# Transformer block: indexed and differential attention, gating, and a SwiGLU feed-forward

A Trainium2 kernel in Tile, and a series of changes to it. Each change is traced through the code, then its result is given.

The kernel records every instruction as an `Op` in `Order`, which derives dependencies from the buffers and keys that each one reads and writes; `issue` then emits the ops in the planned order. Weight units are loaded, split into a high and a low part by `split` or `split_o`, and consumed by `three`, which adds three TensorE products per term in a PSUM `Bank`. Attention heads, key selection, gates and up-projections are recorded in the order of `PROG`, with ScalarE, VectorE and GpSimd between the matmuls. The second feed-forward product forms sums of blocks in `fz`, `fy`, `fn` and `fm` for the first `2 * NP` hidden blocks and multiplies the rest directly. Buffers share slots by tag, and a slot passes on when all ops of its buffer are done.

## The inputs

The reference program's inputs, by name, type and shape:

~~~text
x: float32 [1, 512, 1024]
c: float32 [1, 1024]
w_ada: float32 [1, 1024, 6144]
b_ada: float32 [1, 6144]
norm1_g: float32 [1, 1024]
w_in: float32 [1, 1024, 5444]
qn_a: float32 [1, 64]
kn_a: float32 [1, 64]
qn_b: float32 [1, 64]
kn_b: float32 [1, 64]
lam_q1: float32 [1, 64]
lam_k1: float32 [1, 64]
lam_q2: float32 [1, 64]
lam_k2: float32 [1, 64]
subln_g: float32 [1, 128]
w_up_a: float32 [1, 512, 1024]
w_up_b: float32 [1, 512, 1024]
w_o: float32 [1, 1024, 1024]
norm2_g: float32 [1, 1024]
w_ff1: float32 [1, 1024, 2816]
w_ff3: float32 [1, 1024, 2816]
w_ff2: float32 [1, 2816, 1024]
~~~

## The kernel

This version passes the check below. Parts that the changes do not touch are left out, as marked.

~~~python
import heapq
from contextlib import ExitStack, contextmanager
import numpy as np
import concourse.bass as bass
import concourse.tile as tile
from concourse import bass_isa, mybir
from concourse._compat import with_exitstack
F32 = mybir.dt.float32
BF16 = mybir.dt.bfloat16
F32R = mybir.dt.float32r
AF = mybir.ActivationFunctionType
ALU = mybir.AluOpType
AX = mybir.AxisListType
P = 128
S = 512
D = 1024
DFF = 2816
NB = 4
EPS = 1e-6
LAMBDA_INIT = 0.2
MASKED = -3.0e38
TAKEN = -3.4e38
BIG = 1.0e30
A_SLOPE = [2.0 ** -(h + 1) for h in range(8)]
B_SLOPE = [2.0 ** -(2 * (h + 1)) for h in range(4)]
C_T, C_SC, N_CST = 0, 512, 520
V_BS, V_BH, V_G1, V_BS2, V_BH2, V_G2, V_QA, V_KA, V_QB, V_KB, V_SUB, V_CC, V_EYE = 0, 8, 16, 24, 32, 40, 48, 49, 50, 51, 52, 53, 61
N_VEC = 61 + P
QUADS = ["qb0", "kb0", "vb0", "qb1", "kb1", "vb1", "qa0", "ka0", "va0", "qa1", "ka1", "va1"]
QCOL = {"qa": 0, "ka": 512, "va": 1024, "qb": 1536, "kb": 2048, "vb": 2560}
PROG = """scores s8 g0 qb1 vb0 B1 vb1 B0 g3 qa0 g13 g12 kb1 ka0 s9 s8 s9 B2 va0 s99 s8 qa1 g10 B3 g8 ka1 A2 A0 A3 va1
A1 l2 A4 A6 l2 g2 g9 g5 A5 l2 A7 u0 g1 l2 u1 k1 g11 k1 g14 k1 g7 k1 g15 k1 u2 k1 u3 k1 g4 k1 g6 u4 u5 u6 u7 l99 k99"""
PROG = PROG.split()
NP, FD, FY = 9, 1, 3
def _units():
    u = [("p", k) for k in range(8)]
    for w in PROG:
        if w in QUADS:
            u += [(w, 0), (w, 1)]
        elif w[0] == "g":
            u.append(("g", int(w[1:])))
        elif w[0] == "u":
            u.append(("up", int(w[1:])))
    u += [("o", k, h) for h in range(2) for k in range(4)]
    for j in range(22):
        u += [("f1", j), ("f3", j)]
    for k in range(NP):
        u += [("fe", k), ("fo", k)]
    for k in range(NP):
        u += [("go", k), ("gt", k)]
    u += [("f2", j) for j in range(2 * NP, 22)]
    return u
UNITS = _units()
UIX = {u: i for i, u in enumerate(UNITS)}
# ... lines 55 to 66 left out
def _pack(inp):
    f = {k: np.asarray(v) for k, v in inp.items()}
    w_in = f["w_in"][0]
    def stat(w):
        k = w.shape[0] // P
        return w.reshape(k, P, w.shape[1]).transpose(1, 0, 2).reshape(P, -1)
    wun = np.zeros((len(UNITS), P, 1024), np.float32)
    for i, u in enumerate(UNITS):
# ... lines 75 to 83 left out
        elif u[0] == "up":
            c = slice(128 * u[1], 128 * u[1] + 128)
            w = np.concatenate([stat(f["w_up_a"][0][:, c]), stat(f["w_up_b"][0][:, c])], axis=1)
        elif u[0] == "o":
# ... lines 88 to 103 left out
    def tcol(i):
        return sec[i].T.reshape(8, P, 1024)
# ... lines 106 to 108 left out
    def col(v):
        return v.reshape(8, P).T
# ... lines 111 to 116 left out
    for c, n in ((V_QA, "qn_a"), (V_KA, "kn_a"), (V_QB, "qn_b"), (V_KB, "kn_b")):
        vec[:, c] = np.tile(f[n][0], 2)
# ... lines 119 to 132 left out
W_MOVE, L_MOVE, S_MOVE = 250, -200, -100
ON_DVE = ('f1', 'f3', 'f2', 'p', 'o', 'up') + tuple(('g', j) for j in (14, 7, 15, 4, 6))
NRAW, NW, NT = 4, 3, 36
DMA_LAG = 2000.0
PE_SLACK = 300.0
FS = 2
DUP_POOL = ('kb0', 'kb1', 'ka0')
HA = 4, 4, 4, 1
XS = (0, 1, 2)
ADA_TAG = "pt"
PC, XE, IB, H_MOVE, GT = 4, 4, 8, 40, 1
LA = 2
NS, NSX, NPT = 4, 6, 4
AI = (0, 1, 2, 3)
BI = (0, 1, 2, 3)
class Ref:
    def __init__(self, v, chain=(), key=None):
        self.v, self.chain, self.key = v, chain, key
    def _add(self, f):
        return Ref(self.v, self.chain + (f,), self.key)
    def __getitem__(self, k):
        return self._add(lambda t: t[k])
    def rearrange(self, p, **kw):
        return self._add(lambda t: t.rearrange(p, **kw))
    def spread(self, shape, axis=None):
        if axis is None:
            return self._add(lambda t: t.to_broadcast(shape))
        return self._add(lambda t: t.unsqueeze(axis).to_broadcast(shape))
    def r(self):
        return self._add(lambda t: t.bitcast(F32R))
    def half(self):
        return self._add(lambda t: t.bitcast(BF16))
    def k(self, key):
        return Ref(self.v, self.chain, key)
    def get(self):
        t = self.v.real()
        for f in self.chain:
            t = f(t)
        return t
class Buf(Ref):
    def __init__(self, pool, tag, shape, name):
        super().__init__(self)
        self.pool, self.tag, self.shape, self.name = pool, tag, shape, name
        self.tile = None
        self.writes, self.reads, self.left = {}, {}, 0
    def real(self):
        if self.tile is None:
            self.tile = self.pool.tile(self.shape, F32, name=self.name, tag=self.tag)
        return self.tile
def _hits(table, key):
    if key is None:
        return [o for l in table.values() for o in l]
    if isinstance(key, frozenset):
        return [o for k in key for o in table.get(k, [])] + table.get(None, [])
    return table.get(key, []) + table.get(None, [])
class Op:
    __slots__ = ("eng", "cost", "fn", "need", "then", "bufs", "new", "prio", "ready", "end", "lat", "start", "last", "seq", "table", "port")
class Order:
    HOP, FREE = 70.0, 200.0
    HOPS = {("PE", "PE"): 0, ("PE", "ACT"): 197, ("PE", "DVE"): 196, ("ACT", "ACT"): 153, ("ACT", "DVE"): 131, ("ACT", "PE"): 230,
            ("ACT", "POOL"): 159, ("DVE", "DVE"): 127, ("DVE", "ACT"): 128, ("DVE", "PE"): 256, ("DVE", "POOL"): 155,
            ("POOL", "DVE"): 60, ("POOL", "POOL"): 100, ("POOL", "PE"): 200, ("POOL", "ACT"): 100}
    BANKS = "mm", "sb", "tb"
    FIFO = ("raw", "whi", "wlo", "h", "m", "sx", "pt", "sb")
    def __init__(self):
        self.ops, self.shift = [], 0
    def op(self, eng, cost, fn, r=(), w=(), lat=0.0, also=(), after=(), table=None, port=False):
        o = Op()
        o.eng, o.cost, o.fn, o.lat = eng, cost, fn, lat
        o.prio = len(self.ops) + self.shift
        o.then, o.ready, o.end, o.last, o.seq = [], 0.0, None, None, len(self.ops)
        o.table, o.port = table, port
        deps, bufs = set(after), {}
        for x in r:
            deps.update(_hits(x.v.writes, x.key))
            if x.v.tag in self.BANKS:
                deps.update(d for d in _hits(x.v.reads, x.key) if d.eng != eng)
            bufs[id(x.v)] = x.v
        for x in w:
            deps.update(_hits(x.v.writes, x.key))
            deps.update(_hits(x.v.reads, x.key))
            bufs[id(x.v)] = x.v
        for x in r:
            for k in x.key if isinstance(x.key, frozenset) else (x.key,):
                x.v.reads.setdefault(k, []).append(o)
        for x in w:
            if x.key is None:
                x.v.writes, x.v.reads = {None: [o]}, {}
            else:
                for k in x.key if isinstance(x.key, frozenset) else (x.key,):
                    x.v.writes[k] = [o]
                    x.v.reads.pop(k, None)
        deps.discard(o)
        o.need = len(deps)
        for d in deps:
            d.then.append(o)
        for x in also:
            bufs[id(x)] = x
        o.bufs = list(bufs.values())
        for b in o.bufs:
            b.left += 1
        self.ops.append(o)
        return o
    @contextmanager
    def moved(self, d):
        self.shift += d
        yield
        self.shift -= d
# ... lines 241 to 332 left out
    def issue(self, slots):
        for o in self.plan(slots)[0]:
            o.fn()
@with_exitstack
def _body(ctx: ExitStack, tc: tile.TileContext, a, out):
    nc = tc.nc
    G = Order()
    pools, slots = {}, {}
    def pool(tag, shape, bufs, space=None):
        kw = {} if space is None else {"space": space}
        pools[tag] = (ctx.enter_context(tc.tile_pool(name="p" + tag, bufs=bufs, **kw)), shape)
        slots[tag] = bufs
    def new(tag, name):
        p, shape = pools[tag]
        return Buf(p, tag, shape, name)
    def pair(tag, name):
        if tag in ("m", "pt"):
            b = new(tag, name)
            return b[:, 0:512].k(0), b[:, 512:1024].k(1)
        return new(tag, name), new(tag, name)
    cpool = ctx.enter_context(tc.tile_pool(name="const", bufs=1))
    def const(n, name):
        return Buf(cpool, name, [P, n], name)
# ... lines 356 to 366 left out
    pool("sb", [P, 512], 2, bass.MemoryType.PSUM)
    pool("tb", [P, 512], 2, bass.MemoryType.PSUM)
    exps = []
    def g(x):
        return x.get() if isinstance(x, Ref) else x
    def refs(*xs):
        return [x for x in xs if isinstance(x, Ref)]
    def act(o, i, n, f=AF.Copy, bias=None, scale=1.0, accum=None, also=(), after=()):
        def fn():
            if f == AF.Copy and bias is None and not isinstance(scale, Ref) and scale == 1.0:
                nc.scalar.copy(g(o), g(i))
            elif f == AF.Copy and bias is None:
                nc.scalar.mul(g(o), g(i), g(scale))
            else:
                kw = {}
                if bias is not None:
                    kw["bias"] = g(bias)
                if accum is not None:
                    kw["accum_out"] = g(accum)
                nc.scalar.activation(g(o), g(i), f, scale=g(scale), **kw)
        table = f if f in (AF.Exp, AF.Sigmoid, AF.Silu) else None
        k, psum = len(refs(bias, scale, accum)), isinstance(i.v, Bank)
        op = G.op("ACT", (52 if psum else 94) + 0.833 * n + 93 * k, fn, refs(i, bias, scale), refs(o, accum), also=also,
                  after=exps if f == AF.Sigmoid else after, table=table)
        if f == AF.Exp:
            exps.append(op)
        return op
    def dve(n, fast, fn, r, w, k=0, two=()):
        G.op("DVE", 69 + (0.52 if fast else 1.04) * n + 61 * k, fn, refs(*r), refs(*w),
             port=bool(two) and not any(isinstance(x.v, Bank) for x in two))
    def sub(o, i, j, n):
        dve(n, False, lambda: nc.vector.tensor_sub(g(o), g(i), g(j)), (i, j), (o,), two=(i, j))
    def add(o, i, j, n):
        dve(n, False, lambda: nc.vector.tensor_add(g(o), g(i), g(j)), (i, j), (o,), two=(i, j))
    def mul(o, i, j, n):
        dve(n, False, lambda: nc.vector.tensor_mul(g(o), g(i), g(j)), (i, j), (o,), two=(i, j))
    def ts(o, i, s1, op0, n, s2=None, op1=None, fast=True):
        kw = {} if op1 is None else {"op1": op1}
        dve(n, fast, lambda: nc.vector.tensor_scalar(g(o), g(i), g(s1), g(s2), op0=op0, **kw), (i, s1, s2), (o,), len(refs(s1, s2)),
            (i,) if fast else ())
    def stt(o, i, s, j, op0, op1, n):
        dve(n, False, lambda: nc.vector.scalar_tensor_tensor(g(o), g(i), g(s), g(j), op0=op0, op1=op1), (i, s, j), (o,), len(refs(s)), (i, j))
    def padd(o, i, j, n):
        G.op("POOL", 147 + 2.106 * n, lambda: nc.gpsimd.tensor_add(g(o), g(i), g(j)), refs(i, j), refs(o), port=True)
    def ttr(o, i, j, scale, init, op0, op1, acc, n):
        dve(n, False, lambda: nc.vector.tensor_tensor_reduce(g(o), g(i), g(j), scale, init, op0, op1, g(acc)), (i, j), (o, acc), two=(i, j))
    def rsum(o, i, n):
        dve(n, False, lambda: nc.vector.tensor_reduce(g(o), g(i), axis=AX.X, op=ALU.add), (i,), (o,))
    def recip(o, i, n):
        dve(8 * n, False, lambda: nc.vector.reciprocal(g(o), g(i)), (i,), (o,))
    def rpow(o, i, m):
        G.op("POOL", 300 + 165 * m, lambda: nc.gpsimd.tensor_tensor(g(o), g(i), g(mhalf[:, 0:1].spread([P, m])), op=ALU.pow),
             refs(i, mhalf), refs(o))
    def rstd(ssq, n, m):
        v, r = new("sm", "v")[:, 0:m], new("sm", "r")[:, 0:m]
        if n == 1:
            ts(v, ssq, EPS, ALU.add, m)
        else:
            ts(v, ssq, 1.0 / n, ALU.mult, m, EPS, ALU.add)
        rpow(r, v, m)
        return r
    def cp(o, i, n):
        return act(o.r(), i, n)
    def sb(o, i, hi, n):
        sub(o.r(), i, hi, n)
    def psub(o, i, hi, n):
        G.op("POOL", 147 + 2.106 * n, lambda: nc.gpsimd.tensor_sub(g(o.r()), g(i), g(hi)), (i, hi), (o,), port=True)
    def dma(o, src, kb, q="SP"):
        eng = {"SP": nc.sync, "ACT": nc.scalar, "POOL": nc.gpsimd}[q]
        G.op("DMA", max(300, kb * 2.55), lambda: eng.dma_start(g(o), src), (), (o,), lat=DMA_LAG)
    class Bank(Buf):
        def __init__(self, name, tag="mm"):
            super().__init__(pools[tag][0], tag, pools[tag][1], name)
            self.count = 0
        def mm(self, ap, lhsT, rhs, n):
            i = self.count
            self.count += 1
            G.op("PE", max(107, 13.4 + n / 2.4),
                 lambda: nc.tensor.matmul(g(ap), g(lhsT.r()), g(rhs.r()), start=i == 0, stop=i == self.count - 1), refs(lhsT, rhs), (ap,))
        def three(self, ap, wh, wl, mh, ml, n):
            self.mm(ap, wh, mh, n)
            self.mm(ap, wh, ml, n)
            self.mm(ap, wl, mh, n)
        def two(self, ap, q, qs, k, kl, ks, n):
            self.mm(ap, q[:, qs], k[:, ks], n)
            self.mm(ap, q[:, qs], kl[:, ks], n)
        def tr(self, ap, in_, idt):
            G.op("PE", 109, lambda: nc.tensor.transpose(g(ap), g(in_), g(idt)), refs(in_, idt), (ap,))
    cst = const(N_CST, "cst")
    vec = const(N_VEC, "vec")
    lamv = new("s", "lamv")[:, 0:256]
    ident, ones = vec[:, V_EYE:].k("eye"), const(P, "ones")
    toep = cst[:, C_T:C_T + S]
    mhalf = const(1, "mhalf")
    dve(1, True, lambda: nc.vector.memset(g(mhalf), -0.5), (), (mhalf,))
    raws, splits, nxt = {}, {}, [0]
    def load(u):
# ... lines 464 to 475 left out
    def split(u):
        if u not in raws:
            load(u)
        if u[0] in ("fe", "go"):
            return
        if u[0] == "fo":
            e, o = raws.pop(("fe", u[1]))[0], raws.pop(u)[0]
            (e0, e1), (o0, o1) = ([x[:, 512 * h:512 * h + 512].k(h) for h in range(2)] for x in (e, o))
            sub(e1, e1, e0, 512)
            sub(o1, o1, e1, 512)
            sub(o0, o0, o1, 512)
            for v, x in ((("fe", u[1]), e), (u, o)):
                hi, lo = new("whi", "whi"), new("wlo", "wlo")
                cp(hi, x, 1024)
                sb(lo, x, hi, 1024)
                splits[v] = (hi, lo)
            return
        if u[0] == "gt":
            o, t = raws.pop(("go", u[1]))[0], raws.pop(u)[0][:, 0:512]
            sub(t, o[:, 512:1024], t, 512)
            for v, x, n in ((("go", u[1]), o, 1024), (u, t, 512)):
                hi, lo = new("whi", "whi")[:, :n], new("wlo", "wlo")[:, :n]
                cp(hi, x, n)
                sb(lo, x, hi, n)
                splits[v] = (hi, lo)
            return
        t, n = raws.pop(u)
        if u[0] == "f2" and u[1] >= 19:
            hi, lo = ([new("t", "f2") for _ in range(2)] for _ in range(2))
            for h in range(2):
                cp(hi[h], t[:, 512 * h:512 * h + 512], 512)
                sb(lo[h], t[:, 512 * h:512 * h + 512], hi[h], 512)
            splits[u] = hi, lo
            return
        hi = new("whi", "whi")
        if u[0] == "p":
            lo = new("wlo", "wlo")
            for x, c, m in ((n, slice(324, 836), 512), (t, slice(0, 324), 324)):
                cp(hi[:, c].k(m), x, m)
                (sb if "p" in ON_DVE else psub)(lo[:, c].k(m), x, hi[:, c].k(m), m)
            splits[u] = (hi, lo)
            return
        cp(hi[:, :n], t[:, :n], n)
        lo = new("wlo", "wlo")
        (sb if u[0] in ON_DVE or u in ON_DVE else psub)(lo[:, :n], t[:, :n], hi[:, :n], n)
        splits[u] = (hi, lo)
    def ahead(upto):
        upto = min(upto, len(UNITS))
        while nxt[0] < upto:
            u = UNITS[nxt[0]]
            with G.moved(-W_MOVE if nxt[0] > 16 else 0):
                (split_o if u[0] == "o" else split)(u)
            nxt[0] += 1
    def take(u):
        ahead(UIX[u] + 1 + (LA if u[0] != "p" or u[1] > 6 else 0))
        return splits.pop(u)
# ... lines 532 to 555 left out
    def scale_x(t):
        if t in XS:
            act(xs[t], xs[t], 1024, scale=xr_[t])
        else:
            ts(xs[t], xs[t], xr_[t], ALU.mult, 1024)
# ... lines 561 to 566 left out
    def one(c, j):
        return c[:, j:j + 1].k(j)
# ... lines 569 to 579 left out
    def hs_(x, k, n0=0, n1=512):
        if k == 0:
            w = 512 // PC
            return x[:, k, n0:n1].k(frozenset((0, p) for p in range(PC) if n0 < p * w + w and n1 > p * w))
        return x[:, k, n0:n1].k(k)
    def make_h(cb):
        b, f = Bank("xT", "tb"), new("t", "xT")
        pieces = PC if cb == 0 else 1
        n = 512 // pieces
        for p in range(pieces):
            for t in range(p * NB // pieces, (p + 1) * NB // pieces):
                b.tr(b[:, t * P:(t + 1) * P].k(p), xs[t][:, cb * P:(cb + 1) * P], ident)
            c = slice(p * n, p * n + n)
            act(f[:, c].k(p), b[:, c].k(p), n, AF.Identity, bias=one(hcol, cb), scale=one(acol, cb))
            h, l = (x[:, cb, c].k((0, p) if cb == 0 else cb) for x in (hh, hl))
            cast = cp(h, f[:, c].k(p), n)
            sb(l, f[:, c].k(p), h, n)
        return cast
    def stat_mm(bank, w, k, c=None, m=128, n0=0, n1=512, key=None):
        c = k * P if c is None else c
        ws = slice(c, c + m)
        bank.three(bank[:m, 0:n1 - n0], w[0][:, ws].k(key), w[1][:, ws].k(key), hs_(hh, k, n0, n1), hs_(hl, k, n0, n1), n1 - n0)
    def quad_mm(banks, w, k, t, w0=None, key=None):
        bank = banks[t // 2]
        c = (t % 2) * 256
        w0 = (k % 4) * 256 if w0 is None else w0
        ws = slice(w0, w0 + 256)
        n0 = t * P
        bank.three(bank[:, c:c + 256], hs_(hh, k, n0, n0 + P), hs_(hl, k, n0, n0 + P), w[0][:, ws].k(key), w[1][:, ws].k(key), 256)
    gk, gtmp, sub8 = const(8, "gk"), const(2, "gtmp"), const(1, "sub8")
    def make_gains():
        mul(gtmp[:, 0:1], vec[:, V_QA:V_QA + 1], vec[:, V_KA:V_KA + 1], 1)
        mul(gtmp[:, 1:2], vec[:, V_QB:V_QB + 1], vec[:, V_KB:V_KB + 1], 1)
        ts(gk[:, 0:4], cst[:, C_SC:C_SC + 4], gtmp[:, 0:1], ALU.mult, 4)
        ts(gk[:, 4:8], cst[:, C_SC + 4:C_SC + 8], gtmp[:, 1:2], ALU.mult, 4)
        ts(sub8, vec[:, V_SUB:V_SUB + 1], 1.0 - LAMBDA_INIT, ALU.mult, 1)
    store = {}
    HALF = slice(0, 64), slice(64, 128)
    def stack(out, b, n):
        for e in range(2):
            x = HALF[e]
            cp(out[e][x, :n].k(0), b[x, :n], n)
        for e in range(2):
            x, y = HALF[e], HALF[1 - e]
            sb(out[e][y, :n].k(1), b[x, :n], out[e][x, :n].k(0), n)
    def pcopy(o, i, n):
        G.op("POOL", 72 + 0.95 * n, lambda: nc.gpsimd.tensor_copy(g(o.r()), g(i.r())), refs(i), refs(o))
    def pzero(o, n, after):
        G.op("POOL", 72 + 0.82 * n, lambda: nc.gpsimd.memset(g(o), 0.0), (), (o,), after=after)
    def quad_out(name, banks):
        kind, br, n = name[0], name[1], int(name[2])
        if kind == "v":
# ... lines 632 to 640 left out
            else:
                for q in range(2):
                    h, l = new("t", "vbh"), new("t", "vbl")
                    cp(h, banks[q], 512)
                    sb(l, banks[q], h, 512)
                    tl.append((h, l))
            store[name] = tl
# ... lines 648 to 650 left out
        for q in range(2):
            sq = new("s", "sq")
            squared = act(sq, banks[q], 512, AF.Square, also=out[0] + out[1])
            rsum(ssq[:, 8 * q:8 * q + 8].k(q), sq.rearrange("p (a b) -> p a b", b=64), 512)
        r = rstd(ssq, 64, 16)
        qn = []
        for q in range(2):
            s = new("s", "qn")
            mul(s.rearrange("p (a b) -> p a b", b=64), banks[q].rearrange("p (a b) -> p a b", b=64),
                r[:, 8 * q:8 * q + 8].spread([P, 8, 64], 2), 512)
            qn.append(s)
        res = []
        for pr in range(2):
            b = Bank("qkT", "tb")
            for t in range(NB):
                c = (t % 2) * 256 + pr * P
# ... lines 667 to 669 left out
            else:
                c = 2 * n + pr + (4 if br == "b" else 0)
                for e in range(2):
                    x, y = HALF[e], HALF[1 - e]
                    gc = gk[x, c:c + 1]
                    act(out[pr][e][x, :].k(0).r(), b[x, :], 512, scale=gc)
                    if name in DUP_POOL:
                        pcopy(out[pr][e][y, :].k(1), out[pr][e][x, :].k(0), 512)
                    else:
                        act(out[pr][e][y, :].k(1).r(), b[x, :], 512, scale=gc)
                for e in range(2):
                    x, gc = HALF[e], gk[HALF[e], c:c + 1]
# ... lines 682 to 686 left out
    def gate_out(j, b):
        gates[j] = new("t", "gate")
        act(gates[j], b, 512)
    def quad(name):
        banks = [Bank(name), Bank(name)]
        for k2 in range(2):
            w = take((name, k2))
            for t in range(NB):
                for k in range(4):
                    quad_mm(banks, w, 4 * k2 + k, t)
        quad_out(name, banks)
    nlam = const(1, "nlam")
    def make_lam():
        lj, l2, l3 = new("s", "lj"), new("sm", "l2"), new("sm", "l3")
        ttr(lj[:, 0:64], lamv[:, 0:64], lamv[:, 64:128], 1.0, 0.0, ALU.mult, ALU.add, l2[:, 0:1], 64)
        ttr(lj[:, 0:64], lamv[:, 128:192], lamv[:, 192:256], 1.0, 0.0, ALU.mult, ALU.add, l2[:, 1:2], 64)
        act(l3[:, 0:2], l2[:, 0:2], 2, AF.Exp)
        sub(nlam, l3[:, 1:2], l3[:, 0:1], 1)
        ts(nlam, nlam, LAMBDA_INIT, ALU.subtract, 1)
    for cb in range(8):
        ada_col(0, cb)
        if cb == 7:
            ahead(UIX["p", 7] + 1)
            dma(cst, a["cst"], 266)
            dma(lamv, a["lam"][0].partition_broadcast(P), 128)
            make_gains()
            act(csc, vec[:, V_CC:V_CC + 8], 8, AF.Silu, after=(cast,))
        w = take(("p", cb))
        if cb == 0:
            scale_x(NB - 1)
        with G.moved(-H_MOVE if cb else 0):
            cast = make_h(cb) if cb == 0 else (make_h(cb), cast)[1]
        if cb == 0:
            bi = [Bank("idx", x) for x in ("sb", "sb", "tb")]
            bq, bk = [Bank("qb0"), Bank("qb0")], [Bank("kb0"), Bank("kb0")]
            idle = Bank("idle", "tb")
            with G.moved(60):
                for _ in range(13):
                    G.op("PE", 500, lambda: nc.tensor.matmul(g(idle[:, 0:256]), g(cs[:, 0:P]), g(cs[:, 0:256]), start=True, stop=True),
                         (cs,), (idle,))
        def index_mm():
            stat_mm(bi[2], w, cb, c=256, m=68, key=324)
            stat_mm(bi[0], w, cb, c=0, n0=128, key=324)
            stat_mm(bi[1], w, cb, c=128, n0=128, key=324)
        if cb >= IB:
            index_mm()
        for t in range(NB):
            quad_mm(bq, w, cb, t, 324, 512)
            quad_mm(bk, w, cb, t, 580, 512)
        if cb < IB:
            index_mm()
    quad_out("qb0", bq)
    quad_out("kb0", bk)
    qit, kit = [new("m", "qi") for _ in range(2)], new("m", "ki")
    kih, kil = kit[:, 0:512], kit[:, 512:1024]
    for e in range(2):
        cp(kih[HALF[e]].k((0, e)), bi[2][0:64, :], 512)
    sb(kil[0:64].k(0), bi[2][0:64, :], kih[0:64].k((0, 0)), 512)
    cp(kil[64:128].k(1), kil[0:64].k(0), 512)
    for j in range(2):
        for e in range(2):
            x, s = HALF[e], slice(384 * e, 384 * e + 384)
            cp(qit[j][x, s].k((0, e)), bi[j][x, 0:384], 384)
        for e in range(2):
            x, y, s = HALF[e], HALF[1 - e], slice(384 * e, 384 * e + 384)
            sb(qit[j][y, s].k((1, e)), bi[j][x, 0:384], qit[j][x, s].k((0, e)), 384)
    wit = new("s", "wit")
    act(wit[64:68, :], bi[2][64:68, :], 512)
    bw = Bank("wi", "tb")
    for i in range(1, NB):
        bw.tr(bw[:, 4 * i:4 * i + 4], wit[64:68, i * P:(i + 1) * P], ident[64:68, 64:68])
    wi = const(16, "wi")
    act(wi[:, 4:16], bw[:, 4:16], 12)
    make_lam()
    m1, m2 = new("m", "sc"), new("m", "sc")
    sc = [None, m1[:, 0:256].k(1), m1[:, 256:640].k(2), m2[:, 0:512]]
    dist = [toep[:, 384:512]] + sc[1:]
    def scores(i):
        n = P * (i + 1)
        for h in range(4):
            b = Bank("score", "sb")
            e = h % 2
            c = 384 * e + (i - 1) * P
            q, qs = qit[h // 2], slice(c, c + P)
            b.mm(b[:, :n], q[:, qs].k(frozenset(((0, e), (1, e)))), kih[:, 0:n].k(frozenset(((0, 0), (0, 1)))), n)
            b.mm(b[:, :n], q[:, qs].k(frozenset(((0, e), (1, e)))), kil[:, 0:n], n)
            r = b
            act(r[:, :n], b[:, :n], n, AF.Relu)
            w = wi[:, 4 * i + h:4 * i + h + 1]
            if h == 0:
                ts(sc[i], r[:, :n], w, ALU.mult, n)
            else:
                stt(sc[i], r[:, :n], w, sc[i], ALU.mult, ALU.add, n)
        x = sc[i][0:64, n - 64:n]
        dve(64, True, lambda: nc.vector.memset(g(x), MASKED), (), (x,))
    def select_round(i):
        m8 = new("sm", "m8")[:, 0:8]
        n = P * (i + 1)
        s = sc[i]
        dve(n, False, lambda: nc.vector.max(g(m8), g(s)), (s,), (m8,))
        dve(n, False, lambda: nc.vector.match_replace(g(s), g(m8), g(s), TAKEN), (m8, s), (s,))
    def select_end(i):
        n = P * (i + 1)
        ts(sc[i], sc[i], TAKEN, ALU.not_equal, n, BIG, ALU.mult)
        padd(sc[i], sc[i], toep[:, 384 - P * i:512], n)
    def att_exp(q, k, e, i, d, slope, sums):
        n = P * (i + 1)
        b = Bank("S", "sb")
        qs = slice(i * P, (i + 1) * P)
        b.two(b[:, :n], q[e], qs, k[e], k[2 + e], slice(0, n), n)
        s, nm = new("sx", "sx"), new("sm", "nm")[:, 0:1]
        ttr(s[:, :n], b[:, :n], d, slope, 3.0e38, ALU.add, ALU.min, nm, n)
        act(s[:, :n], s[:, :n], n, AF.Exp, bias=nm, scale=-1.0, accum=sums)
        return s
    def place(kb, i):
        if kb == 0:
            return 0, i * P
        if kb == 1:
            return 1, (i - 1) * P
        if kb == 2:
            return 2, (i - 2) * P
        return 1, 384
    def transposed(ps):
        his, los = [], []
        for bn, n in ((0, 512), (1, 512), (2, 256)):
            b = Bank("PT", "tb")
            for i in range(NB):
                for kb in range(i + 1):
                    pb, c = place(kb, i)
                    if pb == bn:
                        b.tr(b[:, c:c + P], ps[i][:, kb * P:(kb + 1) * P], ident)
            h, l = pair("pt", "pt")
            cp(h[:, :n], b[:, :n], n)
            sb(l[:, :n], b[:, :n], h[:, :n], n)
            his.append(h)
            los.append(l)
        return his, los
    yt = {}
    def head_b(h):
# ... lines 826 to 828 left out
        for i in range(NB):
# ... lines 830 to 834 left out
            recip(ra[:, 0:2], sums[:, 0:2], 2)
            mul(ra[:, 1:2].k(1), ra[:, 1:2], nlam, 1)
            act(pm[0][:, :nn], pm[0][:, :nn], nn, scale=ra[:, 0:1].k(0))
            if i in BI:
                act(pm[1][:, :nn], pm[1][:, :nn], nn, scale=ra[:, 1:2])
                padd(pm[0][:, :nn], pm[1][:, :nn], pm[0][:, :nn], nn)
            else:
                stt(pm[0][:, :nn], pm[1][:, :nn], ra[:, 1:2], pm[0][:, :nn], ALU.mult, ALU.add, nn)
            ps.append(pm[0])
        his, los = transposed(ps)
        ot = Bank("PVb", "tb")
        for kb in range(NB):
            bn, c = place(kb, kb)
# ... lines 848 to 904 left out
    def gate(j):
        w = take(("g", j))
        b = Bank("gate", "tb" if j == 0 and GT else "mm")
        for k in range(8):
            stat_mm(b, w, k)
        gate_out(j, b)
# ... lines 911 to 932 left out
    def ada_row(s, k):
# ... lines 934 to 942 left out
        if k == 7:
            gb = new("m", "gbc")
            h, l = new("whi", "acch"), new("wlo", "accl")
            cp(h, acc, 1024)
            sb(l, acc, h, 1024)
            for e in range(2):
                c = slice(512 * e, 512 * e + 512)
                b = Bank("acc", "tb")
                b.mm(b, ones, h[:, c], 512)
                b.mm(b, ones, l[:, c], 512)
                act(gb[:, c].k(e), b, 512)
            accs[s] = gb
    rounds = [(i, r) for i in range(1, NB) for r in range(17)]
    def select(n):
        for _ in range(n):
            if rounds:
                i, r = rounds.pop(0)
                with G.moved(S_MOVE):
                    if r < 16:
                        select_round(i)
                    else:
                        select_end(i)
    late, late2 = [("r", 0, k) for k in range(8)], [("c", 1, cb) for cb in range(8)]
    last = [("r", 1, k) for k in range(8)]
    def ada_late(n):
        for _ in range(n):
            if late:
                k, s, j = late.pop(0)
                with G.moved(L_MOVE):
                    if k == "c":
                        ada_col(1, j)
                    else:
                        ada_row(s, j)
    def ada_cols(n):
        for _ in range(n):
            if late2:
                with G.moved(L_MOVE):
                    ada_col(1, late2.pop(0)[2])
    ohl = {}
    onum = [0]
    def split_o(u):
        load(u)
        t, _ = raws.pop(u)
        _, k, h = u
        if u in (("o", 0, 0), ("o", 1, 0)):
            raws[u] = (t, 1024)
            split(u)
            hi, lo = splits.pop(u)
            for kk in range(2):
                ohl[2 * k + kk, h] = (hi[:, kk * 512:kk * 512 + 512], lo[:, kk * 512:kk * 512 + 512])
            return
        for kk in range(2):
            i = onum[0]
            onum[0] += 1
            tag = "pt" if i < 4 else ("sx" if i < 7 else "t")
            hi, lo = pair(tag, "wo")
            cp(hi, t[:, kk * 512:kk * 512 + 512], 512)
            (sb if "o" in ON_DVE else psub)(lo, t[:, kk * 512:kk * 512 + 512], hi, 512)
            ohl[2 * k + kk, h] = (hi, lo)
    for w in PROG:
        if w in QUADS:
            quad(w)
        elif w == "scores":
            for i in range(1, NB):
                scores(i)
        else:
            {"s": select, "A": head_a, "B": head_b, "g": gate, "u": up, "l": ada_late, "k": ada_cols}[w[0]](int(w[1:]))
    ahead(UIX[("o", 3, 1)] + 1)
    h2h, h2l = new("h", "h2h"), new("h", "h2l")
    x2 = {}
    for t in range(NB):
        xr = new("m", "xr")
        dma(xr, a["x"][t * P:(t + 1) * P, :], 512)
        ss, s1 = new("sm", "x2s"), new("sm", "x2q")
        bw = [Bank("wo", "mm") for _ in range(2)]
        ts_ = slice(t * P, (t + 1) * P)
        for k, h in [(k, h) for h in range(2) for k in range(8)] if t else [(k, h) for ks in (range(7), (7,)) for h in range(2) for k in ks]:
            mh, ml = merged[k]
            oh, ol = ohl[k, h]
            bw[h].three(bw[h], mh[:, ts_], ml[:, ts_], oh, ol, 512)
        for h in range(2):
            b = bw[h]
            xn = new("t", "x2")
            hs = slice(512 * h, 512 * h + 512)
            mul(xn, b, accs[0][:, hs], 512)
            add(xn, xn, xr[:, hs].k(h), 512)
            x2[t, h] = xn
            act(xr[:, hs].k(h), xn, 512, AF.Square, accum=ss[:, h:h + 1].k(h))
        add(s1[:, 0:1], ss[:, 0:1], ss[:, 1:2], 1)
        r = rstd(s1[:, 0:1], 1024, 1)
        xm = new("m", "xm")
        def part(x, h):
            return x[:, 512 * h:512 * h + 512].k(frozenset((h, c) for c in range(4)))
        for h in range(2):
            ts(part(xm, h), x2[t, h], r, ALU.mult, 512)
        for h in range(2):
            b = Bank("h2T", "tb")
            for c in range(4):
                cb = 4 * h + c
                b.tr(b[:, c * P:(c + 1) * P], xm[:, cb * P:(cb + 1) * P].k((h, c)), ident)
            for c in range(4):
                cb = 4 * h + c
                o, i = xm[:, cb * P:(cb + 1) * P].k((h, c)), b[:, c * P:(c + 1) * P]
                if c < HA[t]:
                    act(o, i, P, AF.Identity, bias=one(hcol, 8 + cb), scale=one(acol, 8 + cb))
                else:
                    ts(o, i, one(acol, 8 + cb), ALU.mult, P, one(hcol, 8 + cb), ALU.add, fast=False)
            src = part(xm, h).rearrange("p (c x) -> p c x", c=4)
            dh = h2h[:, 4 * h:4 * h + 4, t * P:(t + 1) * P].k((t, h))
            dl = h2l[:, 4 * h:4 * h + 4, t * P:(t + 1) * P].k((t, h))
            cp(dh, src, 512)
            sb(dl, src, dh, 512)
    fs = {}
    fz = [new("t", "fz") for _ in range(NP)]
    fy = [new("t", "fy") for _ in range(NP)]
    fn = [new("t", "fn") for _ in range(NP)]
    fm = [new("t", "fm") for _ in range((NP + 1) // 2)]
    early = [("pt", "m"), ("m", "m"), ("pt", "pt")]
    ftags = ["sx"] * (NSX // 2) + ["pt"]
    fa, fb = {}, {}
    def form(k):
        f11, f22 = (fz[k][:, 256 * h:256 * h + 256].k(h) for h in range(2))
        f12, f21 = (fy[k][:, 256 * h:256 * h + 256].k(h) for h in range(2))
        s1, s2 = (fn[k][:, 256 * h:256 * h + 256].k(h) for h in range(2))
        c = 256 * (k % 2)
        add(s1, f21, f22, 256)
        sub(s2, s1, f11, 256)
        sub(f21, f11, f21, 256)
        sub(fm[k // 2][:, c:c + 256].k(k % 2), f12, s2, 256)
    def parts(x, h, l, after=(), n=512):
        x, h, l = x[:, 0:n], h[:, 0:n], l[:, 0:n]
        act(h.r(), x, n, after=after)
        sb(l, x, h, n)
        return h, l
    def split_first(k, his, los):
        fa[k] = [parts(x, h, l) for x, h, l in zip((fz[k], fn[k]), his, los)]
    late = last
    ffw, ffb = {}, {}
    def ff_mm(j, n0, n1):
        if j not in ffw:
            ffw[j] = take(("f1", j)), take(("f3", j))
            ffb[j] = Bank("ff1"), Bank("ff3")
        for b, w in zip(ffb[j], ffw[j]):
            for k in range(8):
                ks = slice(k * P, (k + 1) * P)
                hk = [x[:, k, n0:n1] for x in (h2h, h2l)]
                if n1 < 512:
                    hk = [x.k(frozenset((t, k // 4) for t in range(n1 // P))) for x in hk]
                b.three(b[:, n0:n1], w[0][:, ks], w[1][:, ks], hk[0], hk[1], n1 - n0)
    for j in range(FS):
        ff_mm(j, 0, 256)
    for j in range(22):
# ... lines 1095 to 1098 left out
        s = new("s", "silu")
        act(s, b1, 512, AF.Silu)
        k = j // 2
        if k >= NP:
            mul(s, b3, s, 512)
            h, l = pair(ftags[j - 2 * NP], "f")
            cp(h, s, 512)
            sb(l, s, h, 512)
            fs[j] = (h, l)
            continue
        for h in range(2):
            z = (fz if h == j % 2 else fy)[k]
            c = slice(256 * h, 256 * h + 256)
            mul(z[:, c].k(h), b3[:, c], s[:, c], 256)
        if j % 2:
            form(k)
            if k < len(early):
                split_first(k, *(pair(x, "fh") for x in early[k]))
    more = [x[:, i, :].k(i) for x in (new("h", "fh"), new("h", "fh")) for i in range(8)]
    pa, pc = [Bank("ff2a") for _ in range(2)], [Bank("ff2c") for _ in range(2)]
    pb, pd = [Bank("ff2b", "sb") for _ in range(2)], [Bank("ff2d", "tb") for _ in range(2)]
    def prods(banks, hl_, c0, w, n0):
        hi, lo = hl_
        for i, b in enumerate(banks):
            c = slice(c0 + i * P, c0 + i * P + P)
            b.three(b, hi[:, c], lo[:, c], w[0][:, n0:n0 + 512], w[1][:, n0:n0 + 512], 512)
    for k in range(NP):
        we, wo_ = take(("fe", k)), take(("fo", k))
        if len(early) <= k + FD < NP:
            split_first(k + FD, (more.pop(0), more.pop(0)), (new("t", "fl"), new("t", "fl")))
        if k >= FY and more:
            fb[k - FY] = parts(fy[k - FY], more.pop(0), new("t", "fl"))
        z, n = fa[k]
        todo = [(pa, z, 0, we, 0), (pc, n, 0, we, 512), (pb, n, 256, wo_, 512), (pd, z, 256, wo_, 0)]
        if k == NP - 1:
            todo[1:3] = todo[2:0:-1]
        for x in todo:
            prods(*x)
    ue, uv, uw = [], [], []
    for i in range(2):
        e, v, w = new("t", "ue"), new("t", "uv"), new("t", "uw")
        done = act(e, pa[i], 512)
        add(v, pb[i], e, 512)
        add(w, pc[i], v, 512)
        add(v, pd[i], v, 512)
        ue.append(e)
        uv.append(v)
        uw.append(w)
    pg, pe, pf = [Bank("ff2g") for _ in range(2)], [Bank("ff2e") for _ in range(2)], [Bank("ff2f", "sb") for _ in range(2)]
    for k in range(NP):
        y = fb[k] if k in fb else parts(fy[k], new("t", "fh"), new("t", "fl"), (done,))
        if k % 2 == 0:
            m = parts(fm[k // 2], new("t", "fh"), new("t", "fl"), (done,), min(512, 256 * (NP - k)))
        wo_, wt = take(("go", k)), take(("gt", k))
        prods(pg, y, 0, wo_, 0)
        prods(pe, m, 256 * (k % 2), wo_, 512)
        prods(pf, y, 256, wt, 0)
    ob = {}
    def rest_of(u, t, h):
        mul(u, u, accs[1][:, 512 * h:512 * h + 512], 512)
        add(x2[t, h], u, x2[t, h], 512)
    for i in range(2):
        x = new("t", "ux")
        add(x, pf[i], uw[i], 512)
        add(uv[i], pf[i], uv[i], 512)
        ob[i, 0], ob[i, 1], ob[2 + i, 0], ob[2 + i, 1] = pg[i], pe[i], Bank("ff2", "tb"), Bank("ff2", "sb")
        for u, t, h in ((ue[i], i, 0), (uw[i], i, 1), (uv[i], 2 + i, 0), (x, 2 + i, 1)):
            rest_of(u, t, h)
    NK = 2 * NP
    ws = {}
    for j in range(NK, 22):
        ws[j] = [x if isinstance(x, list) else (x[:, 0:512], x[:, 512:1024]) for x in take(("f2", j))]
    for t in range(NB):
        for h in range(2):
            ts_ = slice(t * P, (t + 1) * P)
            b = ob[t, h]
            halves = ((0, 256), (256, 512)) if (t, h) == (NB - 1, 1) else ((0, 512),)
            for n0, n1 in halves:
                n, c = n1 - n0, slice(n0, n1)
                gs, rest = accs[1][:, 512 * h + n0:512 * h + n1], x2[t, h][:, c]
                if n0:
                    b, c = Bank("ff2"), slice(0, n)
                for j in range(NK, 22):
                    b.three(b[:, c], fs[j][0][:, ts_], fs[j][1][:, ts_], *(x[h][:, n0:n1] for x in ws[j]), n)
                o = new("s", "out")[:, 0:n]
                mul(o, b[:, c], gs, n)
                add(o, o, rest, n)
                q = nc.sync if h == 0 or n0 else nc.scalar
                G.op("DMA", max(460, 1.44 * n),
                     lambda o=o, q=q, t=t, d0=512 * h + n0, n=n: q.dma_start(out[t * P:(t + 1) * P, d0:d0 + n], g(o)), (o,), (), lat=2000.0)
    with tc.manual_schedule():
        G.issue(slots)
def kernel(**inputs):
    import concourse.bacc as _bacc
    from concourse.bass_utils import run_bass_kernel_spmd as _run
    nc = _bacc.Bacc("TRN2", target_bir_lowering=False, num_devices=1)
    arrays = {f"in_{k}": v for k, v in _pack(inputs).items()}
    a = {k[3:]: nc.dram_tensor(k, v.shape, mybir.dt.from_np(v.dtype), kind="ExternalInput").ap() for k, v in arrays.items()}
    out = nc.dram_tensor("out_y", (S, D), F32, kind="ExternalOutput").ap()
    with tile.TileContext(nc) as tc:
        _body(tc, a, out)
    r = _run(nc, [arrays], core_ids=[0])
    return r.results[0]["out_y"].reshape(1, S, D)
~~~

## The check

Each version is built for the chip and then run in the instruction-level simulator with its race detector on. The run must end, and the outputs must be finite and agree with the reference within bounds. A version can fail by a data race (a PSUM bank conflict among them), a semaphore race, a deadlock, NaN or inf, wrong values, a read of memory that it has not written, or a refusal by the build. The simulator fills memory that was never written with NaN and refuses most reads of bytes that still belong to an earlier tile. Tile gives a tile its slot at its first write; tiles of one tag take their slots in the order in which the code first writes them, while other ready work may be reordered; a deadlock over slots is found when the kernel is built.

## Change 1, to the kernel above

~~~diff
--- before.py
+++ after.py
@@ -31,7 +31,7 @@
 PROG = """scores s8 g0 qb1 vb0 B1 vb1 B0 g3 qa0 g13 g12 kb1 ka0 s9 s8 s9 B2 va0 s99 s8 qa1 g10 B3 g8 ka1 A2 A0 A3 va1
 A1 l2 A4 A6 l2 g2 g9 g5 A5 l2 A7 u0 g1 l2 u1 k1 g11 k1 g14 k1 g7 k1 g15 k1 u2 k1 u3 k1 g4 k1 g6 u4 u5 u6 u7 l99 k99"""
 PROG = PROG.split()
-NP, FD, FY = 9, 1, 3
+NP, FD = 8, 1
 def _units():
     u = [("p", k) for k in range(8)]
     for w in PROG:
@@ -1014,14 +1014,13 @@
         xr = new("m", "xr")
         dma(xr, a["x"][t * P:(t + 1) * P, :], 512)
         ss, s1 = new("sm", "x2s"), new("sm", "x2q")
-        bw = [Bank("wo", "mm") for _ in range(2)]
-        ts_ = slice(t * P, (t + 1) * P)
-        for k, h in [(k, h) for h in range(2) for k in range(8)] if t else [(k, h) for ks in (range(7), (7,)) for h in range(2) for k in ks]:
-            mh, ml = merged[k]
-            oh, ol = ohl[k, h]
-            bw[h].three(bw[h], mh[:, ts_], ml[:, ts_], oh, ol, 512)
         for h in range(2):
-            b = bw[h]
+            b = Bank("wo", "mm")
+            for k in range(8):
+                mh, ml = merged[k]
+                ts_ = slice(t * P, (t + 1) * P)
+                oh, ol = ohl[k, h]
+                b.three(b, mh[:, ts_], ml[:, ts_], oh, ol, 512)
             xn = new("t", "x2")
             hs = slice(512 * h, 512 * h + 512)
             mul(xn, b, accs[0][:, hs], 512)
@@ -1057,9 +1056,9 @@
     fy = [new("t", "fy") for _ in range(NP)]
     fn = [new("t", "fn") for _ in range(NP)]
     fm = [new("t", "fm") for _ in range((NP + 1) // 2)]
-    early = [("pt", "m"), ("m", "m"), ("pt", "pt")]
-    ftags = ["sx"] * (NSX // 2) + ["pt"]
-    fa, fb = {}, {}
+    early = [("pt", "m"), ("m", "m"), ("t", "t")]
+    ftags = ["sx"] * (NSX // 2) + ["pt"] * (NPT - 1)
+    fa = {}
     def form(k):
         f11, f22 = (fz[k][:, 256 * h:256 * h + 256].k(h) for h in range(2))
         f12, f21 = (fy[k][:, 256 * h:256 * h + 256].k(h) for h in range(2))
@@ -1069,10 +1068,9 @@
         sub(s2, s1, f11, 256)
         sub(f21, f11, f21, 256)
         sub(fm[k // 2][:, c:c + 256].k(k % 2), f12, s2, 256)
-    def parts(x, h, l, after=(), n=512):
-        x, h, l = x[:, 0:n], h[:, 0:n], l[:, 0:n]
-        act(h.r(), x, n, after=after)
-        sb(l, x, h, n)
+    def parts(x, h, l, after=()):
+        act(h.r(), x, 512, after=after)
+        sb(l, x, h, 512)
         return h, l
     def split_first(k, his, los):
         fa[k] = [parts(x, h, l) for x, h, l in zip((fz[k], fn[k]), his, los)]
@@ -1126,8 +1124,6 @@
         we, wo_ = take(("fe", k)), take(("fo", k))
         if len(early) <= k + FD < NP:
             split_first(k + FD, (more.pop(0), more.pop(0)), (new("t", "fl"), new("t", "fl")))
-        if k >= FY and more:
-            fb[k - FY] = parts(fy[k - FY], more.pop(0), new("t", "fl"))
         z, n = fa[k]
         todo = [(pa, z, 0, we, 0), (pc, n, 0, we, 512), (pb, n, 256, wo_, 512), (pd, z, 256, wo_, 0)]
         if k == NP - 1:
@@ -1146,9 +1142,9 @@
         uw.append(w)
     pg, pe, pf = [Bank("ff2g") for _ in range(2)], [Bank("ff2e") for _ in range(2)], [Bank("ff2f", "sb") for _ in range(2)]
     for k in range(NP):
-        y = fb[k] if k in fb else parts(fy[k], new("t", "fh"), new("t", "fl"), (done,))
+        y = parts(fy[k], more.pop(0) if more else new("t", "fh"), new("t", "fl"), (done,))
         if k % 2 == 0:
-            m = parts(fm[k // 2], new("t", "fh"), new("t", "fl"), (done,), min(512, 256 * (NP - k)))
+            m = parts(fm[k // 2], new("t", "fh"), new("t", "fl"), (done,))
         wo_, wt = take(("go", k)), take(("gt", k))
         prods(pg, y, 0, wo_, 0)
         prods(pe, m, 256 * (k % 2), wo_, 512)
@@ -1177,7 +1173,10 @@
                 n, c = n1 - n0, slice(n0, n1)
                 gs, rest = accs[1][:, 512 * h + n0:512 * h + n1], x2[t, h][:, c]
                 if n0:
-                    b, c = Bank("ff2"), slice(0, n)
+                    first = new("s", "first")[:, 0:n]
+                    mul(first, b[:, c], gs, n)
+                    add(first, first, rest, n)
+                    b, c, rest = Bank("ff2"), slice(0, n), first
                 for j in range(NK, 22):
                     b.three(b[:, c], fs[j][0][:, ts_], fs[j][1][:, ts_], *(x[h][:, n0:n1] for x in ws[j]), n)
                 o = new("s", "out")[:, 0:n]
~~~

The change lowers `NP` to 8, drops the early `fy` splits, builds the `wo` banks one half at a time, retags some split buffers, and computes `first` from the old bank before the last output's second half. Two things are to be checked: whether matmuls have written every column of `b` that `first` reads, and whether the `pt` and `t` slots suffice for the new `ftags` and `early`.

When `(t, h) == (NB - 1, 1)`, `halves` gives (0, 256) and (256, 512), and `b` is `ob[3, 1]`, a new `Bank("ff2", "sb")`. On the first trip `b.three(b[:, c], ...)` writes columns 0 to 255 for `j` from 16 to 21; nothing else writes this bank. On the second trip `c` is columns 256 to 511, and `mul(first, b[:, c], gs, n)` is recorded before `b` is replaced. It reads a half that no matmul of this tile wrote.

Tag `sb` has 2 slots. Its preceding tiles are the two `pf` banks, "ff2f", written over 512 columns, so the two `sb` banks of `ob` inherit their slots. The Trainium skill's PSUM page states that a first matmul clears written-bits, not data. The upper half therefore still holds `pf` bytes, and a chip would add stale sums to the output.

`pt` serves one pair in `early` and three in `ftags`, 4 for `NPT` 4. Before the `fe` loop `t` holds 8 `x2`, 8 `fy`, 4 `fm`, 5 `fz`, 5 `fn` and 4 splits, 34 tiles, and each later `split_first` adds two and frees two, within `NT` 36. The unwritten half of `b` alone breaks this version.

Verdict: it reads memory that it has not written, or goes out of bounds.

Result: the version read memory that it had not written, or went out of bounds.

~~~text
RuntimeError: Attempt to read data for psum tensor ff2_7543 (id: 301) accessed memory that's potentially conflicting with
  - ff2f_7082 (line 180, id: 297)
~~~

## Change 2, to the kernel above

~~~diff
--- before.py
+++ after.py
@@ -1014,14 +1014,13 @@
         xr = new("m", "xr")
         dma(xr, a["x"][t * P:(t + 1) * P, :], 512)
         ss, s1 = new("sm", "x2s"), new("sm", "x2q")
-        bw = [Bank("wo", "mm") for _ in range(2)]
-        ts_ = slice(t * P, (t + 1) * P)
-        for k, h in [(k, h) for h in range(2) for k in range(8)] if t else [(k, h) for ks in (range(7), (7,)) for h in range(2) for k in ks]:
-            mh, ml = merged[k]
-            oh, ol = ohl[k, h]
-            bw[h].three(bw[h], mh[:, ts_], ml[:, ts_], oh, ol, 512)
         for h in range(2):
-            b = bw[h]
+            b = Bank("wo", "mm")
+            for k in range(8):
+                mh, ml = merged[k]
+                ts_ = slice(t * P, (t + 1) * P)
+                oh, ol = ohl[k, h]
+                b.three(b, mh[:, ts_], ml[:, ts_], oh, ol, 512)
             xn = new("t", "x2")
             hs = slice(512 * h, 512 * h + 512)
             mul(xn, b, accs[0][:, hs], 512)
~~~

The change allocates each `wo` bank inside the loop over `h` and issues its matmuls just before that half's `mul`, in one order for every `t`. Two things are to be checked: whether each `wo` bank gets all eight `k` products before `mul` reads it, and whether the `mm` slots and the `ohl` buffers are still taken and released in an order that can complete.

Inside the loop over `h`, `b.three` runs for `k` from 0 to 7, giving 24 matmuls per bank. `start=i == 0` marks the first, and `stop` compares with `self.count` when the op is issued, so it marks the 24th. Each matmul writes `b` with key None and so depends on the one before it; `mul(xn, b, ...)` reads `b` and depends on the 24th. All eight products are in place when it reads.

`sb` and `tb` hold two banks each, and `pa` with `pc` need four `mm` banks at once, so `mm` has four of the eight PSUM banks. A `wo` bank is released after its 24 matmuls and one `mul`. No later `wo` matmul of the loop reads `xn`, `ss` or `xm`, so a wait for an `mm` slot ends.

`ahead(UIX[("o", 3, 1)] + 1)` fills all 16 `ohl` pairs before the loop. Each is read in four passes over `t` and released after the last. Five pairs hold 10 `t` tiles and `x2` takes 8 more, whichever order the halves use. Nothing closes a circle.

Verdict: it passes the check.

Result: the version passed the check.

## Change 3, to the kernel above

~~~diff
--- before.py
+++ after.py
@@ -710,20 +710,19 @@
             dma(cst, a["cst"], 266)
             dma(lamv, a["lam"][0].partition_broadcast(P), 128)
             make_gains()
-            act(csc, vec[:, V_CC:V_CC + 8], 8, AF.Silu, after=(cast,))
+            act(csc, vec[:, V_CC:V_CC + 8], 8, AF.Silu)
         w = take(("p", cb))
         if cb == 0:
             scale_x(NB - 1)
         with G.moved(-H_MOVE if cb else 0):
-            cast = make_h(cb) if cb == 0 else (make_h(cb), cast)[1]
+            make_h(cb)
         if cb == 0:
+            idle = Bank("idle")
+            for _ in range(6):
+                G.op("PE", 700, lambda: nc.tensor.matmul(g(idle[:, 0:256]), g(cs[:, 0:P]), g(cs[:, 0:256]), start=True, stop=True),
+                     (cs,), (idle,))
             bi = [Bank("idx", x) for x in ("sb", "sb", "tb")]
             bq, bk = [Bank("qb0"), Bank("qb0")], [Bank("kb0"), Bank("kb0")]
-            idle = Bank("idle", "tb")
-            with G.moved(60):
-                for _ in range(13):
-                    G.op("PE", 500, lambda: nc.tensor.matmul(g(idle[:, 0:256]), g(cs[:, 0:P]), g(cs[:, 0:256]), start=True, stop=True),
-                         (cs,), (idle,))
         def index_mm():
             stat_mm(bi[2], w, cb, c=256, m=68, key=324)
             stat_mm(bi[0], w, cb, c=0, n0=128, key=324)
@@ -770,7 +769,7 @@
             q, qs = qit[h // 2], slice(c, c + P)
             b.mm(b[:, :n], q[:, qs].k(frozenset(((0, e), (1, e)))), kih[:, 0:n].k(frozenset(((0, 0), (0, 1)))), n)
             b.mm(b[:, :n], q[:, qs].k(frozenset(((0, e), (1, e)))), kil[:, 0:n], n)
-            r = b
+            r = new("s", "relu")
             act(r[:, :n], b[:, :n], n, AF.Relu)
             w = wi[:, 4 * i + h:4 * i + h + 1]
             if h == 0:
~~~

The change drops the `cast` dependency of the `csc` activation, moves a shorter run of `idle` matmuls to an `mm` bank ahead of `bi`, `bq` and `bk`, and writes the Relu result to a `relu` tile in `s`. Two things are to be checked: whether `idle` frees its `mm` slot for the `bq` and `bk` banks, and whether every `relu` read sees only columns its activation wrote.

The six `idle` matmuls read only `cs` and write only `idle`, each with `start=True, stop=True`, and no op reads the bank. `pa` and `pc` accumulate in four `mm` banks together, so `mm` has at least four slots. In code order `idle` is written before `bq` and `bk`, so it takes one slot, three of those four banks take others, and the fourth may wait for it. That wait ends when the sixth matmul is done, since none of the six needs `bq`, `bk` or `bi`. The slot is freed without a circle.

`act(r[:, :n], b[:, :n], n, AF.Relu)` writes columns 0 to `n` - 1 of a new `s` tile, with `n` at most 512. `ts` or `stt` then reads `r[:, :n]`, the same columns, and depends on that activation through `r`. Each `relu` tile has these two ops only and needs no further `s` tile before release.

The `csc` activation reads `vec`, while `cast` wrote part of `hh`. The dropped edge carried no data, and reads of `csc` still depend on its write.

Verdict: it passes the check.

Result: the version passed the check.

## Change 4, on top of change 2

~~~diff
--- before.py
+++ after.py
@@ -31,7 +31,7 @@
 PROG = """scores s8 g0 qb1 vb0 B1 vb1 B0 g3 qa0 g13 g12 kb1 ka0 s9 s8 s9 B2 va0 s99 s8 qa1 g10 B3 g8 ka1 A2 A0 A3 va1
 A1 l2 A4 A6 l2 g2 g9 g5 A5 l2 A7 u0 g1 l2 u1 k1 g11 k1 g14 k1 g7 k1 g15 k1 u2 k1 u3 k1 g4 k1 g6 u4 u5 u6 u7 l99 k99"""
 PROG = PROG.split()
-NP, FD, FY = 9, 1, 3
+NP, FD = 8, 1
 def _units():
     u = [("p", k) for k in range(8)]
     for w in PROG:
@@ -437,7 +437,10 @@
     class Bank(Buf):
         def __init__(self, name, tag="mm"):
             super().__init__(pools[tag][0], tag, pools[tag][1], name)
-            self.count = 0
+            self.count, self.ends = 0, set()
+        def read(self):
+            self.ends.add(self.count - 1)
+            return self
         def mm(self, ap, lhsT, rhs, n):
             i = self.count
             self.count += 1
@@ -1056,9 +1059,9 @@
     fy = [new("t", "fy") for _ in range(NP)]
     fn = [new("t", "fn") for _ in range(NP)]
     fm = [new("t", "fm") for _ in range((NP + 1) // 2)]
-    early = [("pt", "m"), ("m", "m"), ("pt", "pt")]
-    ftags = ["sx"] * (NSX // 2) + ["pt"]
-    fa, fb = {}, {}
+    early = [("pt", "m"), ("m", "m"), ("t", "t")]
+    ftags = ["sx"] * (NSX // 2) + ["pt"] * (NPT - 1)
+    fa = {}
     def form(k):
         f11, f22 = (fz[k][:, 256 * h:256 * h + 256].k(h) for h in range(2))
         f12, f21 = (fy[k][:, 256 * h:256 * h + 256].k(h) for h in range(2))
@@ -1068,10 +1071,9 @@
         sub(s2, s1, f11, 256)
         sub(f21, f11, f21, 256)
         sub(fm[k // 2][:, c:c + 256].k(k % 2), f12, s2, 256)
-    def parts(x, h, l, after=(), n=512):
-        x, h, l = x[:, 0:n], h[:, 0:n], l[:, 0:n]
-        act(h.r(), x, n, after=after)
-        sb(l, x, h, n)
+    def parts(x, h, l, after=()):
+        act(h.r(), x, 512, after=after)
+        sb(l, x, h, 512)
         return h, l
     def split_first(k, his, los):
         fa[k] = [parts(x, h, l) for x, h, l in zip((fz[k], fn[k]), his, los)]
@@ -1125,8 +1127,6 @@
         we, wo_ = take(("fe", k)), take(("fo", k))
         if len(early) <= k + FD < NP:
             split_first(k + FD, (more.pop(0), more.pop(0)), (new("t", "fl"), new("t", "fl")))
-        if k >= FY and more:
-            fb[k - FY] = parts(fy[k - FY], more.pop(0), new("t", "fl"))
         z, n = fa[k]
         todo = [(pa, z, 0, we, 0), (pc, n, 0, we, 512), (pb, n, 256, wo_, 512), (pd, z, 256, wo_, 0)]
         if k == NP - 1:
@@ -1145,9 +1145,9 @@
         uw.append(w)
     pg, pe, pf = [Bank("ff2g") for _ in range(2)], [Bank("ff2e") for _ in range(2)], [Bank("ff2f", "sb") for _ in range(2)]
     for k in range(NP):
-        y = fb[k] if k in fb else parts(fy[k], new("t", "fh"), new("t", "fl"), (done,))
+        y = parts(fy[k], more.pop(0) if more else new("t", "fh"), new("t", "fl"), (done,))
         if k % 2 == 0:
-            m = parts(fm[k // 2], new("t", "fh"), new("t", "fl"), (done,), min(512, 256 * (NP - k)))
+            m = parts(fm[k // 2], new("t", "fh"), new("t", "fl"), (done,))
         wo_, wt = take(("go", k)), take(("gt", k))
         prods(pg, y, 0, wo_, 0)
         prods(pe, m, 256 * (k % 2), wo_, 512)
~~~

The change lowers `NP` to 8, drops the early `fy` splits and the width argument of `parts`, retags split buffers, and adds `ends` and `read` to `Bank`. Two things are to be checked: whether `ftags`, `early` and `more` supply a free slot for each split buffer in first-write order, and whether every column of `fm` that the full-width `parts` reads has been written by `form`.

With `NP` 8, `j` from 16 to 21 indexes six `ftags` entries. Three `sx` pairs use 6 tiles, equal to `NSX`. Three `pt` pairs plus the one in `early[0]` use 4, equal to `NPT`. `more` holds 16 pieces: `split_first` takes two for each `k` from 3 to 7, 10 in all, and the first six `y` splits take the rest; the last two use `t`. The `f2` units 16 to 18 are held together in `ws` and take three `whi` and three `wlo` tiles, equal to `NW`.

Before the `fe` loop `t` holds 8 `x2`, 8 `fy`, 4 `fm`, 5 `fz`, 5 `fn` and the 4 splits of `("t", "t")`, 34 tiles. The version it starts from holds 8, 9, 5, 6 and 6 there, also 34. Each later `split_first` adds two low parts and frees one `fz` and one `fn`, so `NT` 36 is not passed.

`form(k)` writes 256 columns of `fm[k // 2]` from `256 * (k % 2)`. For `k` from 0 to 7 that fills both halves of all four tiles. `parts` reads them with key None, so it depends on both writes, and all 512 columns are defined. `read` has no caller, and `mm` uses only `count`.

Verdict: it passes the check.

Result: the version passed the check.
